# A change to a kernel

A Trainium2 kernel in Tile. Each change is traced through the code before it is run; then its result is given, and at the end why.

## The inputs

From the reference program:

~~~python
D_MODEL = 1024
BATCH = 1
SEQ = 512
DEPTH = 2
GRID_W = 64
CTX_LEN = 256
A_GROUPS = 4
A_GROUP_DIM = 128
A_WIDTH = A_GROUPS * A_GROUP_DIM
B_WIDTH = 512
CONV_WIDTH = 31
CONV_PAD = (CONV_WIDTH - 1) // 2
AB_IN = A_WIDTH + 2 * B_WIDTH
AB_MIX = A_WIDTH + B_WIDTH
C_HEADS = 4
C_KV_HEADS = 2
C_GROUP = C_HEADS // C_KV_HEADS
C_HEAD_DIM = 128
C_WIDTH = C_HEADS * C_HEAD_DIM
C_KV_WIDTH = C_KV_HEADS * C_HEAD_DIM
D_HEADS = 4
D_NOPE = 128
D_ROPE = 64
D_V = 128
Q_LORA = 384
KV_LORA = 256
D_WIDTH = D_HEADS * D_V
CD_IN = C_WIDTH + 2 * C_KV_WIDTH + Q_LORA + KV_LORA + D_ROPE
CD_SPLITS = [C_WIDTH, C_WIDTH + C_KV_WIDTH, C_WIDTH + 2 * C_KV_WIDTH,
             C_WIDTH + 2 * C_KV_WIDTH + Q_LORA, C_WIDTH + 2 * C_KV_WIDTH + Q_LORA + KV_LORA]
CD_MIX = C_WIDTH + D_WIDTH
Q_BLOCK = 128
ROPE_THETA = 10000.0
N_GROUPS = 4
EXPERTS_PER_GROUP = 8
N_EXPERTS = N_GROUPS * EXPERTS_PER_GROUP
TOP_K = 2
EXPERT_FF = 512
EXPERT_BLOCK = 128
N_MOD = 6
RMS_EPS = 1e-6
DEPTH_2 = 1
def setup_inputs(seed=0):
    out = dict(first_inputs(seed))
    for name, value in second_inputs(seed + 1).items():
        if name != "x":
            out[name + "_2"] = value
    return out
def setup_inputs(seed=0):
    import zlib
    import numpy as np
    out = dict(_drawn_inputs(seed))
    spreads = {}
    factors = {'ctx': 4.233,
     'norm_mix_g': 3.633,
     'conv_b': 6.257,
     'conv_norm_g': 4.451,
     'q_norm_g': 8.0,
     'k_norm_g': 8.0,
     'cq_norm_g': 8.0,
     'ckv_norm_g': 8.0,
     'w_uq': 2.687,
     'router_grp_b': 5.963,
     'router_exp_b': 7.002,
     'norm_ffn1_2': 2.935,
     'norm_mix_2': 4.056,
     'cmp_pe_k_2': 8.0,
     'cmp_pe_v_2': 3.309,
     's5_a_re_2': 64.0,
     's5_a_im_2': 17.019,
     's5_log_dt_2': 20.285,
     's5_b_re_2': 29.726,
     's5_b_im_2': 32.011,
     's5_c_re_2': 31.025,
     's5_c_im_2': 31.909,
     's5_b_glu_2': 64.0,
     'norm_ffn2_2': 3.22,
     'norm_ple_2': 52.584}
    for name, (base, spread) in spreads.items():
        noise = np.random.default_rng([zlib.crc32(name.encode()), seed]).standard_normal(out[name].shape)
        drawn = base * np.exp(spread * noise) if base else spread * noise
        out[name] = jnp.asarray(drawn.astype(out[name].dtype))
    for name, factor in factors.items():
        out[name] = (out[name] * factor).astype(out[name].dtype)
    return out
~~~

## The kernel

This version passes the check below. Parts that the changes do not touch are left out, as marked.

~~~python
from contextlib import ExitStack
from itertools import chain
import numpy as np
import concourse.bass as bass
import concourse.tile as tile
import concourse.bacc as bacc
from concourse import mybir
from concourse.bass_utils import run_bass_kernel_spmd
DT = mybir.dt
F32 = DT.float32
F32R = DT.float32r
BF = DT.bfloat16
# ... lines 13 to 17 left out
L, CL, T, D = 512, 256, 768, 1024
KD = 8
CH = 1024
EPS = 1e-6
AX = mybir.AxisListType
NE = 32
NX = 15
FIRST = (2, 2)
MANY = (8, 4)
Q_LORA, KV_LORA = 384, 256
BIG = 1 << 20
SEGS = [(0, 512), (512, 256)]
class Split:
    def __init__(self, hi, lo):
        self.hi, self.lo = hi, lo
    def __getitem__(self, ix):
        return Split(self.hi[ix], self.lo[ix])
class Tiles:
    def __init__(self, n, first):
        self.n, self.parts = n, [first]
# ... lines 38 to 42 left out
class Kernel:
    def __init__(self, tc, A):
        self.tc, self.nc, self.A = tc, tc.nc, A
        self.n = 0
        self.live = []
        self.fenced, self.behind, self.last_raw, self.in_turn = 0, [], None, False
        self.pe_turn, self.pe_last = False, None
    def uid(self, s):
        self.n += 1
        return f"{s}_{self.n}"
    def spread(self, g):
        if g is not None and next(g, self) is not self:
            self.live.append(g)
    def tick(self):
        self.live = [g for g in self.live if next(g, self) is not self]
# ... lines 58 to 71 left out
    def split_tile(self, pool, shape, tag, bufs=None):
        kw = {} if bufs is None else {"bufs": bufs}
        return Split(pool.tile(shape, F32R, name=self.uid(tag + "h"), tag=tag + "h", **kw),
                     pool.tile(shape, F32R, name=self.uid(tag + "l"), tag=tag + "l", **kw))
    def turn_of(self, rings):
        at = rings[0][2][0] % sum(r[1] for r in rings)
        rings[0][2][0] += 1
        for pool, n, _, *tag in rings:
            if at < n:
                return (pool, *tag)
            at -= n
    def raw(self, src, queue=None):
        pool, *tag = self.turn_of(self.rings)
        t = pool.tile([128, CH], F32, name=self.uid("raw"), tag=(tag or ["raw"])[0])
# ... lines 86 to 91 left out
        with ExitStack() as st:
            ins = self.behind.pop(0) if self.behind else None
# ... lines 94 to 110 left out
    def fence(self):
        self.fenced = 3
    def blocks(self, src):
        total = src.shape[1]
        for o in range(0, total, CH):
            n = min(CH, total - o)
            w = self.weight(src[:, o:o + n])
            for b in range(0, n, 128):
                yield w[:, b:b + 128]
# ... lines 120 to 125 left out
        mm(ps, a.hi, b.hi, start=start, stop=False)
        mm(ps, a.hi, b.lo, start=False, stop=False)
        mm(ps, a.lo, b.hi, start=False, stop=stop)
# ... lines 129 to 132 left out
        return self.psum.tile([128, 512], F32, name=self.uid("ps"), tag=tag, bufs=self.banks[tag])
    def linear(self, blocks, X, kt, nt, segs, evac, lead=0, prek=None, each=None):
        nt = list(nt)
        while nt:
            ns, nt = (nt[:lead], nt[lead:]) if lead else (nt[:1], nt[1:])
            pss = [[self.bank() for _ in segs] for _ in ns]
# ... lines 139 to 146 left out
            lead = 0
# ... lines 148 to 163 left out
        ps = self.bank(tag)
# ... lines 165 to 179 left out
    def rows(self, r, q, tag="mm"):
        nc, n = self.nc, q.shape[-1]
        for o in range(0, n, 4):
# ... lines 183 to 185 left out
            nc.scalar.activation(r[:, 128 * o:128 * (o + c)], ps[:, :128 * c], AF.Copy)
    def normed(self, dst, k, x, r, segs, gains, shifts, pool):
        nc = self.nc
        t = pool.tile([128, x.shape[-1]], F32, name=self.uid("nt"), tag="tmp", bufs=2)
        for i, (o, c) in enumerate(segs):
            s = slice(o, o + c)
            nc.vector.scalar_tensor_tensor(t[:, s], x[:, s], gains[i], r[:, s], op0=ALU.mult, op1=ALU.mult)
            hi, lo = dst.hi[:, k, s], dst.lo[:, k, s]
            if shifts is None:
                nc.scalar.activation(hi, t[:, s], AF.Copy)
                nc.vector.tensor_tensor(lo, t[:, s], hi.bitcast(F32), ALU.subtract)
            else:
                nc.scalar.activation(hi, t[:, s], AF.Identity, bias=shifts[i])
                nc.vector.scalar_tensor_tensor(lo, t[:, s], shifts[i], hi.bitcast(F32),
                                               op0=ALU.add, op1=ALU.subtract)
    def gained(self, dst, k, x, gain):
        self.nc.scalar.activation(dst.hi[:, k], x, AF.Copy, scale=gain)
        self.nc.vector.scalar_tensor_tensor(dst.lo[:, k], x, gain, dst.hi[:, k].bitcast(F32), op0=ALU.mult, op1=ALU.subtract)
    def setup(self, ctx):
        tc, nc, A = self.tc, self.nc, self.A
# ... lines 206 to 209 left out
        self.wrings = [(pool("wsp", 3), 3, [0])]
# ... lines 211 to 220 left out
        self.gcol = cst.tile([128, 10, 8], F32, name="gcol")
        nc.gpsimd.dma_start(self.gcol, A["gcol"])
# ... lines 223 to 230 left out
        for l, n in enumerate(FIRST):
# ... lines 232 to 237 left out
    def right(self, name):
        st = ExitStack()
        return st, st.enter_context(self.tc.tile_pool(name=self.uid(name), bufs=1, side="right", reuse_waits="tile"))
    def open_x(self, ctx, n):
        st, self.xp = self.right("xp")
# ... lines 243 to 249 stand in the diff
    def load_x(self):
        self.X = self.xp.tile([128, KD, T], F32, name="X", tag="X")
        for k in range(KD):
            self.nc.sync.dma_start(self.X[:, k], self.A["xT"][:, k])
    def mod_start(self, pool):
        nc, A = self.nc, self.A
# ... lines 256 to 268 left out
    def mod_parts(self, l, a, b, step=1):
# ... lines 270 to 272 left out
        ps = self.bank("mod")
        for i, n in enumerate(ns):
# ... lines 275 to 281 left out
            yield
        t = self.mp.tile([128, 512], F32, name=self.uid("modt"), tag="fold")
        nc.scalar.activation(t, ps, AF.Copy)
        p2 = self.bank()
        for b in range(4):
            nc.tensor.matmul(p2[:, 2 * m * b:2 * m * b + 2 * m], t[:, 128 * b:128 * b + 128], self.sel[:, :2 * m],
                             start=True, stop=True)
        v = lambda u: u[:, l].rearrange("p (n b) j -> p b n j", b=4)[:, :, a:a + step * (m - 1) + 1:step]
        nc.vector.tensor_tensor(v(self.mod), p2[:, :8 * m].rearrange("p (b n j) -> p b n j", b=4, j=2),
# ... lines 291 to 295 left out
    def gain(self, pool, l, part, g, ks=slice(0, 8)):
        n = ks.stop - ks.start
        t = pool.tile([128, n, 2], F32, name=self.uid("gain"))
        self.nc.vector.scalar_tensor_tensor(t, self.mod[:, l, part * 8 + ks.start:part * 8 + ks.stop], 1.0,
                                            self.gcol[:, g, ks].unsqueeze(2).to_broadcast([128, n, 2]),
                                            op0=ALU.add, op1=ALU.mult)
        return t
    def conv(self, pool, groups, taps, out, U, cw, cb, ready):
        nc, V = self.nc, self.nc.vector
        n = 0
        w = U.shape[2] - 30
        for g in groups:
            while ready[0] <= g:
                yield
# ... lines 310 to 334 left out
    def mixer0(self):
        tc, nc, A = self.tc, self.nc, self.A
        V = nc.vector
        with ExitStack() as st:
# ... lines 339 to 398 left out
            W = self.blocks(A["w_in_ab"])
# ... lines 400 to 440 left out
            W = self.blocks(A["w_out_ab"])
            W = chain([next(W) for _ in range(16)], W)
# ... lines 443 to 469 left out
        V = self.nc.vector
        tt = v.shape[1]
        m = pool.tile([128, tt], F32, name=name + "m")
        V.tensor_reduce(m, v, axis=AX.X, op=ALU.max)
# ... lines 474 to 478 left out
        V.tensor_reduce(i, t, axis=AX.X, op=ALU.min)
# ... lines 480 to 483 left out
        nc, V = self.nc, self.nc.vector
# ... lines 485 to 489 left out
        ps = self.bank()
# ... lines 491 to 496 left out
    def router(self, l, lt, pool, p2, n_tok):
        nc = self.nc
        V = nc.vector
        tt = n_tok // 128
# ... lines 501 to 512 left out
        m1, i1, o1 = self.first_max(pool, es, 8, "a")
        V.scalar_tensor_tensor(es, o1, -1e30, es, op0=ALU.mult, op1=ALU.add)
        m2, i2, o2 = self.first_max(pool, es, 8, "b")
        ex = mk("ex", tt)
# ... lines 517 to 529 left out
        ps = self.bank()
# ... lines 531 to 536 left out
        V.tensor_reduce(rg, eg, axis=AX.X, op=ALU.add)
        V.reciprocal(rg, rg)
        den = mk("den", tt)
        V.tensor_scalar(den, ex, 1.0, None, op0=ALU.add)
# ... lines 541 to 551 left out
        V.tensor_reduce(pos, ox, axis=AX.X, op=ALU.add)
# ... lines 553 to 555 left out
    def places(self, l, pool, tt):
        V = self.nc.vector
        oh, pos, _, cnt = self.choice
# ... lines 559 to 565 left out
        V.tensor_reduce(rank, gt, axis=AX.X, op=ALU.add)
        oxr, rk = mk("ox", tt, 2, NE), mk("rk", tt, 2)
        V.tensor_tensor(oxr, oh, rank.unsqueeze(1).unsqueeze(1).to_broadcast([128, tt, 2, NE]), ALU.mult)
        V.tensor_reduce(rk, oxr, axis=AX.X, op=ALU.add)
        g, gi, odd, slot = mk("g", tt, 2), mk("gi", 2, tt, 2, dt=I32), mk("odd", 2, tt, 2), mk("slot", tt, 2)
        V.tensor_scalar(g, rk, float(n1), 0.0, op0=ALU.subtract, op1=ALU.max)
# ... lines 572 to 583 left out
        V.scalar_tensor_tensor(g, g, 128.0, pos, op0=ALU.add, op1=ALU.is_le)
        V.scalar_tensor_tensor(slot, odd[:, 0], 64.0, pos, op0=ALU.mult, op1=ALU.add)
        V.scalar_tensor_tensor(slot, g, float(BIG), slot, op0=ALU.mult, op1=ALU.add)
# ... lines 587 to 589 left out
        V = self.nc.vector
# ... lines 591 to 595 left out
        V.tensor_reduce(f, gt, axis=AX.X, op=ALU.add)
# ... lines 597 to 602 left out
        V.scalar_tensor_tensor(self.cap, self.cap, 128.0, light, op0=ALU.add, op1=ALU.add)
# ... lines 604 to 612 left out
        V = nc.vector
        tt = n_tok // 128
        n, m = rhs.shape[-1] // 3, rhs.shape[-1]
        ps = self.bank()
# ... lines 617 to 633 left out
        nc, V = self.nc, self.nc.vector
# ... lines 635 to 645 left out
        V.tensor_tensor_scan(pos, one, ok, 0.0, op0=ALU.mult, op1=ALU.add)
# ... lines 647 to 655 left out
        at = f("xat", 1)
        V.memset(at, 0.0)
        self.more = (lst, xl, at)
    def overflow(self, l, n_tok, h2d, Yd, p2, x):
        tc, nc = self.tc, self.nc
        V = nc.vector
        tt = n_tok // 128
        lst, xl, at = self.more
        oh, pos, v3, _ = self.choice
        nb = nc.values_load(xl[:, 0:1], min_val=0, max_val=NX)
# ... lines 666 to 706 left out
    eys = 2
    ahead = (24, 24)
    def moe(self, l, n_tok, fg, side_work):
        tc, nc, A = self.tc, self.nc, self.A
        V = nc.vector
        X = self.X
        tt = n_tok // 128
        segs = [s for s in SEGS if s[0] < n_tok]
        h2d = self.dram.tile([n_tok, D], F32, name=f"h2d{l}")
        Yd = self.dram.tile([2 * n_tok, D], F32, name=f"yd{l}")
        with ExitStack() as st:
# ... lines 718 to 721 left out
            with ExitStack() as st1:
                self.rings.append((st1.enter_context(tc.tile_pool(name=f"raw{l}", bufs=self.more_raw[l], reuse_waits="tile")), self.more_raw[l], None))
                wsp, n = self.wrings[0][:2]
                self.rings += [(wsp, n, None, "wh"), (wsp, n, None, "wl")]
                with ExitStack() as st2:
                    p2 = st2.enter_context(tc.tile_pool(name=f"moeh{l}", bufs=1, reuse_waits="tile"))
# ... lines 728 to 776 left out
                    def token_major():
                        for t in range(tt):
                            i = 0 if t < 4 else 1
                            for b in range(2):
                                hr = p2.tile([128, 512], F32, name=self.uid("hr"), tag="hr", bufs=self.hrs)
# ... lines 782 to 786 left out
                                if self.xshift is not None:
                                    nc.scalar.activation(hr, ps, AF.Copy, scale=q[:, t:t + 1])
                                elif 2 * t + b < self.quick:
                                    V.scalar_tensor_tensor(hr, ps, q[:, t:t + 1], sh, op0=ALU.mult, op1=ALU.add)
                                else:
                                    nc.scalar.activation(hr, ps, AF.Copy, scale=q[:, t:t + 1])
                                    nc.gpsimd.tensor_tensor(hr, hr, sh, ALU.add)
                                put_back.append(nc.sync.dma_start(h2d[128 * t:128 * t + 128, 512 * b:512 * b + 512], hr).ins)
                    self.router(l, lt, pool, p2, n_tok)
                    oh, pos, v3, _ = self.choice
                    n1 = FIRST[l] + MANY[l]
                    nb = 1 + MANY[l] + (NE - n1) // 2
                    def lists(name, one_hot, place, bufs):
                        n = one_hot.shape[-1]
                        rhs = p2.tile([128, tt, 2, 3 * n + n % 2], F32R, name=name + "rhs")
# ... lines 802 to 806 left out
                        return self.slots(pool, p2, place, rhs, n_tok, name, bufs)
                    one, place, none = [p2.tile([128, tt, 2], F32, name=x) for x in ("fone", "fplace", "fnone")]
# ... lines 809 to 814 left out
                    self.behind = [None] * self.ahead[l] + put_back[1::2]
                    with tc.issue_after(self.tok_last):
                        placed = self.places(l, p2, tt)
                    later = lists("s", *placed, 4)
                    self.order_list(l, pool, p2)
                    srow, stok, swt = [lambda b, x=x, y=y: y[:, b - 1:b] if b else x for x, y in zip(first, later)]
                turn = [0]
                for i in range(nb - 1 - MANY[l]):
# ... lines 823 to 826 left out
                with ExitStack() as st2:
                    p2 = st2.enter_context(tc.tile_pool(name=f"moee{l}", bufs=1, reuse_waits="tile"))
                    xg = [xg0] + [p2.tile([128, D], F32, name=f"xg{i}") for i in (1, 2)]
                    ex = []
                    self.in_turn = True
                    def start(e):
                        x = xg[e % 3]
                        nc.gpsimd.indirect_dma_start(
                            out=x, out_offset=None, in_=h2d,
                            in_offset=bass.IndirectOffsetOnAxis(ap=stok(turn[e]), axis=0),
                            bounds_check=n_tok - 1, oob_is_err=False)
                        ex.append(self.expert(p2, l, [self.ranked_expert(l, r) for r in ranks(turn[e])], x))
                        next(ex[e])
                    def put(e, y):
                        ysc.append(nc.gpsimd.indirect_dma_start(
                            out=Yd, out_offset=bass.IndirectOffsetOnAxis(ap=srow(turn[e]), axis=0),
                            in_=y, in_offset=None, bounds_check=2 * n_tok - 1, oob_is_err=False))
                        for s in ysc[:-1]:
# ... lines 845 to 867 stand in the diff
                    def add_rows():
                        Yv = Yd.rearrange("(t p j) d -> t p j d", p=128, j=2)
                        ys = []
                        for t in range(tt):
                            ys.append(p2.tile([128, 2, D], F32, name=self.uid("yr"), tag="yr", bufs=2))
                            nc.gpsimd.dma_start(ys[t], Yv[t])
                        yield
                        for t, y in enumerate(ys):
                            V.tensor_tensor(y[:, 0], y[:, 0], y[:, 1], ALU.add)
                            for b in range(2):
# ... lines 878 to 881 left out
                                for k in range(4):
                                    xs = X[:, 4 * b + k, 128 * t:128 * t + 128]
                                    V.scalar_tensor_tensor(xs, ps[:, 128 * k:128 * k + 128], self.mcol(l, 5, 4 * b + k, 0 if t < 4 else 1),
# ... lines 885 to 891 stand in the diff
                    nc.gpsimd.memset(xg[2], 0.0)
                    for e in range(nb):
                        if e == 0:
                            with tc.issue_after(last.ins), tc.issue_after(after_q):
                                next(ex[e])
                        else:
                            if e == own[1]:
                                self.hook, self.pe_turn = (1, rows), True
                            next(ex[e])
                        if e + 1 < nb:
                            start(e + 1)
# ... lines 903 to 910 stand in the diff
                                if e == own[0]:
                                    next(rows)
                        next(ex[e])
                        if e == 2:
                            with tc.issue_after(self.split_last):
                                self.extra(pool)
                            z = p2.tile([128, 2, D], F32, name="zero", tag="yr", bufs=2)[:, 0]
                            nc.gpsimd.memset(z, 0.0)
                            for i in own:
                                put(i, z)
                        if e == self.pause:
                            self.overflow(l, n_tok, h2d, Yd, p2, xg[(e + 2) % 3])
                            self.pe_last = None
# ... lines 924 to 936 stand in the diff
                        self.pe_turn = False
                        return adds
                    sums = [self.bank() for _ in segs]
                    x2 = []
                    for k in adds:
                        if k % 2 == 0:
                            x2 += list(p2.tile([128, 2, D], F32, name=self.uid("x2"), tag="yr", bufs=2).rearrange("p a b -> a p b"))
# ... lines 944 to 956 stand in the diff
        if self.hook:
            for _ in range(self.hook[0]):
                next(self.hook[1], None)
    def pe(self, f, *a, **kw):
        with ExitStack() as st:
            if self.pe_turn and self.pe_last:
                st.enter_context(self.tc.issue_after(self.pe_last))
            i = f(*a, **kw).ins
        self.pe_last = i
        return i
    def group_sums(self, banks, lhs, xs, segs, j):
        for ps, (o, c) in zip(banks, segs):
            for g, x in enumerate(xs):
                self.pe(self.nc.tensor.matmul, ps[32 * g:32 * g + 32, :c], lhs(4 * j + g), x[:, o:o + c], start=j == 0, stop=j == 1,
                        tile_position=(0, 32 * g))
    def group_cols(self, pool, banks, segs, m, ps, tag, bufs):
        nc = self.nc
        sel = pool.tile([128, m], F32, name="qsel")
        for i in range(m):
# ... lines 976 to 985 stand in the diff
        return w.rearrange("(p k) f -> p k f", p=128)
    def expert(self, pool, l, es, x, queue=None):
        nc = self.nc
        mm = lambda *a, **kw: self.pe(nc.tensor.matmul, *a, **kw)
        XT = pool.tile([128, KD, 128], F32, name=self.uid("xt"), tag="xt", bufs=2)
        xv = x.rearrange("p (d k) -> p k d", k=KD)
        for b in range(2):
# ... lines 993 to 996 left out
            if self.xshift is not None:
                self.split_last = nc.vector.tensor_tensor(d, v, self.xshift[:, 4 * b:4 * b + 4].unsqueeze(2).to_broadcast([128, 4, 128]),
                                                          ALU.add).ins
            elif b:
                self.split_last = nc.vector.tensor_copy(d, v).ins
            else:
                nc.scalar.activation(d, v, AF.Copy)
        yield
        parts = [(slice(0, 128), {})] if len(es) == 1 else [(slice(c, c + 64), {"tile_position": (0, c)}) for c in (0, 64)]
        h = pool.tile([128, 512], F32, name=self.uid("eh"), tag="eh", bufs=2)
        for name in ("exp_w_gate", "exp_w_up"):
            ps = self.bank()
            wv = [self.ew(name, l, e) for e in es]
            for c in range(4):
                ws = [self.raw(v[:, 2 * c:2 * c + 2], queue) for v in wv]
                for k in range(2):
                    for (s, kw), w in zip(parts, ws):
                        mm(ps[s], XT[:, 2 * c + k, s], w[:, 512 * k:512 * k + 512],
                           start=c == 0 and k == 0, stop=c == 3 and k == 1, **kw)
                self.hooked()
# ... lines 1017 to 1020 left out
            yield
        HT = pool.tile([128, 4, 128], F32, name=self.uid("ht"), tag="ht", bufs=2)
        ps = self.bank("tp")
# ... lines 1024 to 1027 left out
        pss = [self.bank("dn") for _ in range(2)]
        wv = [self.ew("exp_w_down", l, e) for e in es]
        for k in range(4):
            ws = [self.raw(v[:, k], queue) for v in wv]
# ... lines 1032 to 1037 stand in the diff
        for b in range(2):
            self.nc.scalar.activation(y[:, 512 * b:512 * b + 512], pss[b], AF.Copy, scale=wt)
        return y
    def rope_into(self, pool, x, cos, sin, half, tag="sw"):
        nc = self.nc
        sw = pool.tile([128, L], F32, name=self.uid("sw"), tag=tag, bufs=2)
        for b in range(0, 128, half):
            nc.scalar.activation(sw[b:b + half], x[b ^ half:(b ^ half) + half], AF.Copy)
# ... lines 1046 to 1048 left out
    def part_norm(self, pool, xs, gains, width):
# ... lines 1050 to 1052 left out
        for i, x in enumerate(xs):
# ... lines 1054 to 1066 left out
    def attention(self, ctx, sums):
        tc, nc, A = self.tc, self.nc, self.A
        V = nc.vector
        X = self.X
# ... lines 1071 to 1073 left out
        with ExitStack() as st:
            pa = st.enter_context(tc.tile_pool(name="at", bufs=1, reuse_waits="tile"))
            new_k = lambda tag="kc", bufs=2, p=pa: self.split_tile(p, [128, T], tag, bufs)
            new_v = lambda tag="vc", bufs=2, p=pa: self.split_tile(p, [128, 6, 128], tag, bufs)
            K2, V2 = [new_k() for _ in range(2)], [new_v() for _ in range(2)]
            CQ = self.split_tile(pa, [128, 3, L], "cq")
            CKV = self.split_tile(pa, [128, 2, T], "ckv")
            KR = self.split_tile(pa, [128, T], "kr")
            hg = pa.tile([128, 7], F32, name="hg")
            nc.gpsimd.dma_start(hg, A["hgain"])
            with ExitStack() as s2:
# ... lines 1085 to 1087 left out
                self.rows(r, self.rsq(sums[:, 0], D))
                ga = self.gain(ph, 1, 1, 1)
                H = self.split_tile(ph, [128, KD, T], "H")
# ... lines 1091 to 1093 left out
                W = self.blocks(A["w_in_cd"])
# ... lines 1095 to 1197 left out
            with ExitStack() as s2:
# ... lines 1199 to 1205 left out
                self.X = X = self.xp.tile([128, 12, L], F32, name="X", tag="X")
# ... lines 1207 to 1211 left out
                self.linear(self.blocks(A["w_out_cd"]), MS, KD, range(8), [(0, L)], res, lead=2,
                            prek=lambda k: self.split(MS[:, k], M[:, k]))
    def attend(self, pool, dst, scale, qk, V):
        nc = self.nc
        for hf in range(2):
            PT = self.split_tile(pool, [128, 6, 256], "pt", 3)
            for t in range(2):
# ... lines 1219 to 1221 left out
                for i in range(2):
                    ops = qk(qs, slice(384 * i, 384 * i + 384))
                    for j, (a, b) in enumerate(ops):
# ... lines 1225 to 1231 left out
                nc.scalar.activation(P, P, AF.Copy, scale=mx[:, 3:4])
# ... lines 1233 to 1243 left out
    def norm_rows(self, dst):
        q = self.rsq(self.acc_sums(L), D)
        self.rows(dst, q)
        return q
    def right_h(self, ctx):
        st, pool = self.right("hp")
        ctx.callback(st.close)
        return self.split_tile(pool, [128, KD, L], "H")
    late = 4
    def final_rows(self, dst, dst2, sums):
        V = self.nc.vector
        s = self.small.tile([128, 2, 4], F32, name="fs")
        V.tensor_copy(s, sums[:, :8].rearrange("p (t m) -> p m t", m=2))
        r1 = self.rsq(s[:, 0], D)
        t = self.small.tile([128, 4], F32, name="fr")
        V.tensor_tensor(t, s[:, 1], r1, ALU.mult)
        V.tensor_tensor(t, t, r1, ALU.mult)
        r2 = self.rsq(t, D)
        V.tensor_tensor(r2, r2, r1, ALU.mult)
        self.rows(dst2, r2)
        self.rows(dst, r1)
    def ffn(self, g, w13, w2, adds=None):
        tc, nc, A, X = self.tc, self.nc, self.A, self.X
        V = nc.vector
        with ExitStack() as st:
            self.psums(st, **(dict(mm=8) if adds is None else dict(mm=5, tp=2, sm=1)))
            pool = st.enter_context(tc.tile_pool(name=self.uid("ffn"), bufs=1, reuse_waits="tile"))
            H = self.right_h(st)
            G = Tiles(16, self.split_tile(pool, [128, 16, L], "G"))
            r = self.acc[:, :L]
            gn = self.gcol[:, g]
            sl = ExitStack()
            if adds is not None:
# ... lines 1277 to 1283 stand in the diff
                nc.gpsimd.tensor_tensor(gs[:, :, 1], self.gcol[:, 4], self.gcol[:, 4], ALU.mult)
                sums = self.bank("sm")
                squares = []
            pend = {}
            def made(k):
                next(adds)
                self.gained(H, k, X[:, k, :L], gn[:, k:k + 1])
                x2 = lead.tile([128, L], F32, name=self.uid("x2"), tag="x2", bufs=4)
                nc.scalar.activation(x2, X[:, k, :L], AF.Square)
# ... lines 1293 to 1303 stand in the diff
                self.gained(H, k, X[:, k, :L], gn[:, k:k + 1])
                if k == self.late:
                    self.norm_rows(r)
            def each(n):
                if n == 0 and adds is not None:
# ... lines 1309 to 1318 stand in the diff
                    V.tensor_tensor(s, ps, r, ALU.mult)
                    nc.scalar.activation(s, s, AF.Silu)
                    pend[0] = s
                else:
                    s = pend[0]
# ... lines 1324 to 1333 stand in the diff
                    self.drain()
            else:
                self.linear(W, H, KD, range(2, 32), [(0, L)], evac)
            G.more(self.split_tile(st.enter_context(tc.tile_pool(name=self.uid("ffn"), bufs=1, reuse_waits="tile")), [128, 6, L], "G2"))
            self.linear(W, H, KD, range(32, 44), [(0, L)], evac)
# ... lines 1339 to 1341 left out
            self.linear(self.blocks(A[w2]), G, 22, range(8), [(0, L)], res)
    def cmul(self, orr, oi, ar, ai, br, bi, t, eng=None):
        tt = (eng or self.nc.vector).tensor_tensor
# ... lines 1345 to 1351 left out
        nc, V = self.nc, self.nc.vector
# ... lines 1353 to 1356 left out
        V.tensor_scalar(k, y, 1.4426950408889634, 12582912.0, op0=ALU.mult, op1=ALU.add)
# ... lines 1358 to 1365 left out
        V.tensor_scalar(k, k, 127.0, None, op0=ALU.add)
        V.tensor_copy(ki, k)
        V.tensor_scalar(ki, ki, 23, None, op0=ALU.logical_shift_left)
# ... lines 1369 to 1373 left out
        nc, V = self.nc, self.nc.vector
# ... lines 1375 to 1394 left out
    def s5_params(self):
        nc, A, p = self.nc, self.A, self.s5p
        V = nc.vector
# ... lines 1398 to 1400 left out
        are, aim = par[:, 0], par[:, 1]
# ... lines 1402 to 1405 left out
        ex = self.exp_exact(p, x2, "ex")
# ... lines 1407 to 1415 left out
        V.tensor_tensor(pw[:, 0, 1], ex[:, 0], co[:, 0], ALU.mult)
        V.tensor_tensor(pw[:, 1, 1], ex[:, 0], si[:, 0], ALU.mult)
# ... lines 1418 to 1425 left out
        yield
# ... lines 1427 to 1443 left out
        yield
# ... lines 1445 to 1451 left out
        for m in range(1, 6):
            yield
# ... lines 1454 to 1462 left out
    def s5_tables(self, pool):
        nc = self.nc
        V, P = nc.vector, nc.gpsimd
# ... lines 1466 to 1476 left out
        P.memset(Bd, 0.0)
        for h in range(2):
# ... lines 1479 to 1484 stand in the diff
            f = lambda i: pw[:, i, :, t4].rearrange("p k t -> p t k").unsqueeze(3).to_broadcast([128, 4, 9, 16])
            g = lambda i: bc[:, 2 + i, t4].unsqueeze(2).to_broadcast([128, 4, 9, 16])
            self.cmul(VV[:, 0], VV[:, 1], g(0), g(1), f(0), f(1), tv, P)
# ... lines 1488 to 1493 stand in the diff
            ps = self.bank()
            for i in range(2):
# ... lines 1496 to 1499 left out
            nc.scalar.activation(KA[:, 112:], ps[:, :128], AF.Copy)
            nc.sync.dma_start(kd[q], KA)
            yield
            for hf in range(2):
                ts = slice(4 * q + 2 * hf, 4 * q + 2 * hf + 2)
                WT = mk("WT", 2, 2, 8, 16)
# ... lines 1506 to 1511 stand in the diff
                    for t in range(2):
                        c = 256 * i + 128 * t
                        nc.tensor.transpose(ps[:, c:c + 128], WT[:, i, t].rearrange("p j i -> p (j i)"), self.ident)
                WO = mk("WO", 512)
                nc.scalar.activation(WO, ps, AF.Copy)
                nc.sync.dma_start(wd[q, :, hf], WO)
    def s5(self, pool, U, YT):
        tc, nc = self.tc, self.nc
        V, P, D = nc.vector, nc.gpsimd, nc.sync
# ... lines 1521 to 1534 left out
        yield
        for q in range(4):
# ... lines 1537 to 1548 left out
            nc.scalar.activation(R.rearrange("p i t c -> p (i t c)"), ps, AF.Copy)
            yield
# ... lines 1551 to 1557 left out
            yield
# ... lines 1559 to 1564 left out
            for h in range(2):
                r = slice(64 * h, 64 * h + 64)
                nc.scalar.activation(S[r, :, :, h, 1:].rearrange("p i t c -> p (i t) c"),
                                     sn[r].rearrange("p i t c -> p (i t) c"), AF.Copy)
            yield
# ... lines 1570 to 1585 left out
        nc, V, P = self.nc, self.nc.vector, self.nc.gpsimd
# ... lines 1587 to 1602 left out
        self.nc.scalar.activation(dst.hi, src, AF.Copy, scale=f)
        self.nc.vector.scalar_tensor_tensor(dst.lo, src, f, dst.hi.bitcast(F32), op0=ALU.mult, op1=ALU.subtract)
    def s5_out(self, pool, YT, MS):
        nc, V = self.nc, self.nc.vector
        YS = self.split_tile(pool, [128, 4, L], "ys")
# ... lines 1608 to 1617 left out
        nc, A = self.nc, self.A
        V = nc.vector
# ... lines 1620 to 1636 left out
        nc, A = self.nc, self.A
        V = nc.vector
        ps = self.bank("cp")
# ... lines 1640 to 1648 left out
        ps = self.bank("cp")
# ... lines 1650 to 1653 left out
        ps = self.bank("cp")
# ... lines 1655 to 1667 left out
    def mixer2(self):
        tc, nc, A = self.tc, self.nc, self.A
        V = nc.vector
        X = self.X
        ud = self.dram.tile([512, 512], F32, name="ud")
        with ExitStack() as st:
            with ExitStack() as s1:
# ... lines 1675 to 1686 left out
                with ExitStack() as s2:
# ... lines 1688 to 1722 left out
                    W = self.blocks(A["w_in_2"])
# ... lines 1724 to 1732 left out
                    pss = [self.bank() for _ in range(4)]
# ... lines 1734 to 1770 left out
        V = self.nc.vector
# ... lines 1772 to 1813 left out
        V, mm = nc.vector, nc.tensor.matmul
# ... lines 1815 to 1881 left out
        tc, nc, A = self.tc, self.nc, self.A
        V = nc.vector
        X = self.X
# ... lines 1885 to 1917 left out
    def run(self):
        tc = self.tc
        with ExitStack() as ctx:
# ... lines 1921 to 1926 left out
            adds = self.moe(1, L, 3, self.s5_params())
# ... lines 1928 to 1946 left out
def arrays(i):
    f = np.float32
    a = {}
    xt = np.concatenate([i["x"][0], i["ctx"][0]], axis=0).T
# ... lines 1951 to 2056 left out
def kernel(**inputs):
    a = arrays(inputs)
    nc = bacc.Bacc("TRN2", target_bir_lowering=False, num_devices=1)
    A = {k: nc.dram_tensor(k, v.shape, F32, kind="ExternalInput").ap() for k, v in a.items()}
    A["out_0_dram"] = nc.dram_tensor("out_0_dram", (128, KD, L), F32, kind="ExternalOutput").ap()
# ... lines 2062 to 2066 left out
~~~

## The check

Each version is built for the chip and then run in the instruction-level simulator with its race detector on. The run must end, and the outputs must be finite and agree with the reference within bounds. A version can fail by a data race, a semaphore race, a deadlock, NaN or inf, wrong values, a read of memory that it has not written, or a refusal by the build. The simulator fills memory that was never written with NaN and refuses most reads of bytes that still belong to an earlier tile. Tile gives a tile its slot at its first write; tiles of one tag take their slots in the order in which the code first writes them, while other ready work may be reordered; a deadlock over slots is found when the kernel is built. The race detector takes semaphore waits and drains, with what follows from them, as order. Queue order serves between TensorE's matmuls and transposes, except in the row-tile case below; on another engine it does not order a compute instruction's write after an earlier compute instruction's read, whatever the distance. It also counts as data races, when nothing orders them, two engines on one PSUM bank and 32-partition quadrant, reads included; two matmuls from different row tiles of one tiling mode into one bank and quadrant; and two Pool instructions in which different Q7 cores both read or both write the same 16 partitions, the cores being counted from each operand's start partition. A wait on an engine's compute instruction covers its earlier compute instructions. Most reads of SBUF or PSUM bytes last written under another tensor's name are refused, padding included.

## Change 1, to the kernel above

~~~diff
--- before.py
+++ after.py
@@ -243,7 +243,8 @@
         s2, p = self.right("rt")
         self.rwg = p.tile([128, n, KD, 36], F32, name="rwg")
         self.rwc = p.tile([128, n, 36], F32, name="rwc")
-        self.own = p.tile([128, L], F32R, name="own") if n == 1 else None
+        self.own = p.tile([128, L], F32R, name="own", tag="own") if n == 1 else None
+        self.rtp = p
         st.callback(s2.close)
         self.close_x, self.close_rt = st.close, s2.close
         ctx.callback(st.close)
@@ -845,23 +846,30 @@
                             tc.declare_no_dep(ysc[-1].ins, s.ins, reason="distinct rows")
                     toks = self.acc[:, :n_tok]
                     nc.gpsimd.iota(toks, pattern=[[1, n_tok]], base=0, channel_multiplier=0, allow_small_or_imprecise_dtypes=True)
-                    def own_parts(e, pss, own):
+                    def own_parts(e, pss, hot):
                         w = swt(turn[e])
-                        YS = self.split_tile(self.turn_of(self.wrings)[0] if is_last else p2, [128, CH], "w" if is_last else "ys", None if is_last else 1)
+                        if e == own[0]:
+                            YS = self.split_tile(p2, [128, CH], "ys", 1)
+                        elif len(segs) == 1:
+                            YS = self.split_tile(self.turn_of(self.wrings)[0], [128, CH], "w")
+                        else:
+                            YS = Split(*[p2.tile([128, CH], F32R, name=self.uid("ys"), tag="xt", bufs=2) for _ in (1, 2)])
                         for b in range(2):
                             o = slice(512 * b, 512 * b + 512)
                             nc.scalar.activation(YS.hi[:, o], pss[b], AF.Copy, scale=w)
                             V.scalar_tensor_tensor(YS.lo[:, o], pss[b], w, YS.hi[:, o].bitcast(F32), op0=ALU.mult, op1=ALU.subtract)
                         tokf = p2.tile([128, 1], F32, name=self.uid("tokf"), tag="tokf", bufs=2)
                         V.tensor_copy(tokf, stok(turn[e]))
-                        V.tensor_scalar(own, toks, tokf, None, op0=ALU.is_equal)
-                        return YS, own
-                    def add_own(YS, own):
+                        V.tensor_scalar(hot, toks, tokf, None, op0=ALU.is_equal)
+                        return YS, hot
+                    def add_own(*blocks):
+                        parts = [(y, hot) for YS, hot in blocks for y in (YS.hi, YS.lo)]
                         for k in range(KD):
                             for i, (o, c) in enumerate(segs):
                                 ps = self.bank("tp")
-                                for j in (YS.hi, YS.lo):
-                                    self.pe(nc.tensor.matmul, ps[:, :c], j[:, 128 * k:128 * k + 128], own[:, o:o + c], start=j is YS.hi, stop=j is YS.lo)
+                                for j, (y, hot) in enumerate(parts):
+                                    self.pe(nc.tensor.matmul, ps[:, :c], y[:, 128 * k:128 * k + 128], hot[:, o:o + c],
+                                            start=j == 0, stop=j == len(parts) - 1)
                                 xs = X[:, k, o:o + c]
                                 V.scalar_tensor_tensor(xs, ps[:, :c], self.mcol(l, 5, k, i), xs, op0=ALU.mult, op1=ALU.add)
                             yield k
@@ -885,7 +893,6 @@
                                                            xs, op0=ALU.mult, op1=ALU.add)
                                 yield
                     own = range(nb - 2, nb)
-                    is_last = False
                     rows = add_rows()
                     start(0)
                     last = V.memset(xg[1], 0.0)
@@ -903,8 +910,7 @@
                         if e:
                             pss = next(ex[e - 1])
                             if e == own[1]:
-                                o1 = self.own or p2.tile([128, n_tok], F32R, name="own", tag="own")
-                                adds = add_own(*own_parts(e - 1, pss, o1))
+                                mine = own_parts(e - 1, pss, self.own or p2.tile([128, n_tok], F32R, name="own", tag="ey", bufs=self.eys))
                                 self.hook = (2 if tt > 4 else 1, rows)
                             else:
                                 put(e - 1, self.rows_of(p2, pss, swt(turn[e - 1])))
@@ -924,13 +930,17 @@
                         if e >= 4:
                             for _ in range(2):
                                 next(side_work, None)
-                    for _ in chain(rows, adds, side_work):
+                    for _ in chain(rows, side_work):
+                        pass
+                    later_adds = len(segs) == 1
+                    adds = add_own(mine) if later_adds else iter(())
+                    self.hook = (2, adds)
+                    pss = next(ex[nb - 1])
+                    for _ in adds:
                         pass
                     self.hook = None
-                    pss = next(ex[nb - 1])
-                    is_last = later_adds = len(segs) == 1
-                    o1 = self.own if later_adds else p2.tile([128, n_tok], F32R, name="own2", tag="own")
-                    adds = add_own(*own_parts(nb - 1, pss, o1))
+                    last = own_parts(nb - 1, pss, self.own or p2.tile([128, n_tok], F32R, name="own2", tag="ey", bufs=self.eys))
+                    adds = add_own(last) if later_adds else add_own(mine, last)
                     self.in_turn = False
                     del self.rings[1:]
                     if later_adds:
@@ -944,13 +954,12 @@
                         a = nc.scalar.activation(x2[k][:, :n_tok], X[:, k, :n_tok], AF.Square)
                         if k % 4 == 3:
                             self.group_sums(sums, lambda k: self.ones.to_broadcast([128, 32]), x2[k - 3:], segs, k // 4)
-                    self.tail = [a.ins]
-                    self.fence()
                     self.pe_turn = False
                     ps = self.bank()
-                    self.group_cols(p2, sums, segs, 1, ps, "eh", 2)
+                    a = self.group_cols(p2, sums, segs, 1, ps, "eh", 2)
                     s = self.cst.tile([128, 1, tt], F32, name=self.uid("sums"))
-                    V.tensor_copy(s[:, 0], ps[:, :tt])
+                    self.tail = [a, V.tensor_copy(s[:, 0], ps[:, :tt]).ins]
+                    self.fence()
         return s
     hook = None
     def hooked(self):
@@ -976,10 +985,11 @@
             nc.vector.tensor_reduce(sel[:, i:i + 1], self.ident[:, i:128:32], axis=AX.X, op=ALU.add)
         for b, (o, c) in zip(banks, segs):
             t = pool.tile([128, 512], F32, name=self.uid("qs"), tag=tag, bufs=bufs)
-            nc.scalar.activation(t[:, :c], b[:, :c], AF.Copy)
+            a = nc.scalar.activation(t[:, :c], b[:, :c], AF.Copy).ins
             for i in range(0, c, 128):
                 q = m * ((o + i) // 128)
                 nc.tensor.matmul(ps[:, q:q + m], t[:, i:i + 128], sel, start=True, stop=True)
+        return a
     def ew(self, name, l, e):
         w = self.A[name]
         w = w[l, e] if isinstance(e, int) else w[l, e].rearrange("a d f -> (a d) f")
@@ -1032,6 +1042,7 @@
             for b in range(2):
                 for (s, kw), w in zip(parts, ws):
                     mm(pss[b][s], HT[:, k, s], w[:, 512 * b:512 * b + 512], start=k == 0, stop=k == 3, **kw)
+            self.hooked()
         yield pss
     def rows_of(self, pool, pss, wt):
         y = pool.tile([128, D], F32, name=self.uid("ey"), tag="ey", bufs=self.eys)
@@ -1277,7 +1288,7 @@
                 lead = sl.enter_context(tc.tile_pool(name="ffnl", bufs=1, reuse_waits="tile"))
                 gn = lead.tile([128, KD], F32, name="gg")
                 V.tensor_tensor(gn, self.gcol[:, 4], self.gcol[:, 5], ALU.mult)
-                r0 = lead.tile([128, L], F32, name="r0")
+                r0 = []
                 gs = lead.tile([128, KD, 32], F32, name="gs")
                 nc.gpsimd.memset(gs, 0.0)
                 nc.gpsimd.memset(gs[:, :, 0], 1.0)
@@ -1293,11 +1304,15 @@
                 squares.append(x2)
             def summed(k):
                 if k % 4 == 3:
+                    self.pe_turn = True
                     self.group_sums([sums], lambda k: gs[:, k], squares[k - 3:k + 1], [(0, L)], k // 4)
+                    self.pe_turn = False
             def prek(k):
                 if adds is not None:
                     for j in ([0, 1] if k == 0 else [k + 1] if k + 1 < KD else []):
                         made(j)
+                    if k == KD - 1:
+                        ahead.extend(next(W) for _ in range(8))
                     if k:
                         summed(k - 1)
                     return
@@ -1309,10 +1324,13 @@
                     summed(KD - 1)
                     ps = self.bank("tp")
                     self.group_cols(lead, [sums], [(0, L)], 2, ps, "x2", 4)
-                    self.final_rows(r0, r, ps)
-                    for j in range(KD):
-                        x = X[:, j, :L]
-                        V.scalar_tensor_tensor(x, x, self.gcol[:, 4, j:j + 1], r0, op0=ALU.mult, op1=ALU.mult)
+                    r0.append(self.rtp.tile([128, L], F32, name="r0", tag="own"))
+                    self.final_rows(r0[0], r, ps)
+            def normed_x():
+                for j in range(KD):
+                    yield
+                    x = X[:, j, :L]
+                    V.scalar_tensor_tensor(x, x, self.gcol[:, 4, j:j + 1], r0[0], op0=ALU.mult, op1=ALU.mult)
             def evac(n, o, c, ps):
                 if n % 2 == 0:
                     s = pool.tile([128, L], F32, name=self.uid("fs"), tag="tmp", bufs=2)
@@ -1324,10 +1342,12 @@
                     V.tensor_tensor(s, ps, s, ALU.mult)
                     V.tensor_tensor(s, s, r, ALU.mult)
                     self.split(G[:, n // 2], s)
-            W = self.blocks(A[w13])
+            W, ahead = self.blocks(A[w13]), []
             self.linear(W, H, KD, range(2), [(0, L)], evac, lead=2, prek=prek, each=each)
             sl.close()
+            W = chain(ahead, W)
             if adds is not None:
+                self.spread(normed_x())
                 with ExitStack() as s1:
                     self.spread(self.s5_tables(s1.enter_context(tc.tile_pool(name="s5t", bufs=1, reuse_waits="tile"))))
                     self.linear(W, H, KD, range(2, 32), [(0, L)], evac)
@@ -1479,6 +1499,7 @@
             r = slice(64 * h, 64 * h + 64)
             P.tensor_copy(Bd[r, :, :, 16 * h:16 * h + 16], B[r])
         yield
+        yield
         for q in range(4):
             t4 = slice(4 * q, 4 * q + 4)
             VV = mk("VV", 2, 4, 9, 16)
@@ -1488,6 +1509,7 @@
             P.tensor_scalar(VV[:, 1], VV[:, 1], -1.0, None, op0=ALU.mult)
             for i in range(2):
                 nc.sync.dma_start(vd[q, :, 4 * i:4 * i + 4], VV[:, i, :, 1:9].rearrange("p t k o -> p t (k o)"))
+            yield
             yield
             KA = mk("KA", 240)
             P.memset(KA[:, :112], 0.0)
@@ -1506,6 +1528,7 @@
                 f = lambda i: pwr[:, i, :, ts].rearrange("p k t -> p t k").unsqueeze(3).to_broadcast([128, 2, 8, 16])
                 g = lambda i: B[:, i, ts].unsqueeze(2).to_broadcast([128, 2, 8, 16])
                 self.cmul(WT[:, 0], WT[:, 1], g(0), g(1), f(0), f(1), tv[:, 0:2, 0:8], P)
+                yield
                 yield
                 ps = self.bank()
                 for i in range(2):
~~~

### Trace

1. Hunks in order.
- `open_x`: `own` gets tag "own"; `self.rtp` keeps its pool.
- `own_parts`/`add_own`: the second own block takes "w" (one segment) or two "xt" slots; `add_own` takes several blocks.
- Loop: own[0]'s parts are kept in `mine`; for two segments the one-hot goes in tag "ey".
- Loop end: `add_own(mine)` runs from the hook during the last down projection (one segment), or jointly with `last` (two).
- `tail`/`fence` move after `group_cols`, which now returns an instruction.
- `hooked()` is added to each down step.
- ffn: `r0` moves to `rtp` tag "own"; `group_sums` runs under `pe_turn`; 8 blocks are fetched ahead; the X scaling becomes `normed_x`.
- `s5_tables`: three more yields.

2. Names. `own_parts` now needs `own` as the range, so the parameter is `hot`. `own = range(nb - 2, nb)` is assigned before any call. `last` is rebound only after the loop, and `last.ins` is read only at e == 0. `add_own(*blocks)` receives (YS, hot) tuples. `is_last` has no remaining printed reader. Names hold.

3. Layer 1 (n_tok 512, one segment). nb = 1+4+(32-6)/2 = 18, own = 16, 17. At e = 17, `own_parts(16)` writes "ys" and `self.own`. Does `own_parts(17)` overwrite `self.own` while block 16 still needs it? `add_own(mine)` yields 8 times; four down steps at 2 each give 8, and `for _ in adds: pass` finishes it before `own_parts(nb - 1, ...)` is emitted. The second write is then an ordinary write-after-read on one tile, for which Tile makes the wait. Closed.

4. Layer 0 (n_tok 768, two segments). nb = 1+8+11 = 20, own = 18, 19. YS of 18 is in "ys". YS of 19 takes two "xt" tiles of 1024*4 = 4096 bytes, the size of XT [128, 8, 128]. Are both slots releasable? XT of 18 and 19 are last read by gate and up matmuls, emitted before `pss = next(ex[nb - 1])`. No later XT is created in this pool. Closed.

5. Tag "ey", bufs 2: the one-hots are 768*4 = 3072 bytes, against 4096 for `rows_of` tiles. The hot of 18 takes one slot once an earlier scatter ends, `own2` takes the other. Could another "ey" tile come between and need the hot's slot? `put(e - 1, ...)` is skipped at e = own[1], and afterwards no expert is put. `overflow` could, but its place is `self.pause`, a left-out value; it writes Yd, which `next(rows)` loads at e = own[0], so its natural place is earlier. Nothing printed puts it between.

6. Accumulation in layer 0: parts are hi, lo of 18, then hi, lo of 19; start at j = 0, stop at j = 3, one "tp" bank, 512 or 256 columns. The Trainium skill's PSUM page has the first matmul clear the bits and the rest add; the group stays open without another start in that bank. The sum equals the two former additions. `iter(())` in the hook is harmless because `hooked` uses `next(..., None)`.

7. Hook in down steps. At e = own[1] the hook is (1, rows), so the down projection of own[0] now advances rows. Can rows need something that this projection makes? Yd loads wait on scatters of experts up to own[0]-1 and on the zero puts at e == 2; own[0] is never scattered. Rows read X, "yr" and their own banks. With `pe_turn` the PE chain follows emission order, and each link depends only on earlier emissions. No cycle. Before own[1] the hook is None.

8. Adds inside the last down projection: `tp` matmuls lie between `dn` matmuls. A `tp` slot frees when VectorE's `scalar_tensor_tensor` has read it, and that needs X after rows, which `chain(rows, side_work)` has already emitted. No `dn` result is awaited. Closed.

9. `tail`: `a` from `group_cols` is already `.ins`, and the tensor_copy has `.ins` taken. The reader of `tail` is left out; it was already a list, and here it goes from one entry to two. No printed line contradicts it.

10. ffn x2 ring, bufs 4. `made(4)` is emitted at prek(3), and `summed(3)` at prek(4) after `made(5)`. So the fifth square waits for group_sums on squares 0 to 3. Now group_sums also follows `pe_last`, the add_own matmul of k = 5. Does that matmul wait on the fifth square? It needs YS, `own` and a `tp` slot, the slot freed by the VectorE addition for an earlier k; none reads x2. The cycle does not form. `summed(7)` follows the adds of k = 7 likewise.

11. Fetch ahead. CH = 1024 gives 8 blocks of 128 per weight tile. The lead of 2 uses 16 blocks, two of the three "w" slots; YS of `last` holds the third. At prek(7), `next(W)` wants the third slot. `made(7)` ran at prek(6), so every reader of YS is already emitted. Its matmuls wait for nothing in the new weight. Whether the lead's 16 blocks are drawn before the k loop is in left-out lines; if they were drawn one by one, the order would break. The order of `blocks` is a plain column walk and `lead` holds both outputs' banks, which fits drawing them first; mixer0 draws 16 ahead too. `chain(ahead, W)` then restores the order for range(2, 32) and range(32, 44). With `adds` None, `ahead` is empty.

12. `r0` in `rtp`, tag "own", one slot, 2048 bytes both ways. First written in `each(0)`, after all add_own reads of `self.own`. `rows` covers 4 blocks of 128, so 512 columns are written under the name r0 before `normed_x` reads. Could the pool be shut first? `right_h` opened H on the same side above it, and H lives to the end of ffn.

13. `normed_x`: `spread` takes it to its first yield, ticks do one j each, and it is finished by the `drain()` before `G2`. X's residual use comes in the final linear, after. All `gained` and Square reads of X precede in emission, so Tile orders them. `r0` outlives `sl.close()`, being outside `lead`. `s5_tables`' extra yields delay work only.

14. Weighing. No printed line leads to a failure. The riskiest new access is the third weight tile over the slot of YS, closed by `made(7)` at prek(6) preceding `if k == KD - 1`; next is `r0` over `own`. Remaining doubt lies in left-out lines of `linear`, `pause` and `tail`. The version is forecast to pass.

Verdict before the run: it passes the check (chance of passing: 77 in 100).

### Result

The version passed the check. It also gave the right result on a Trainium2 chip.

## Why change 1 passed

A near version deadlocked:

~~~text
DeadlockException: Deadlock detected!
Tile raw_1234_6482 (needed by I-6483, InstDMACopy from kernel.py::97) is waiting for a slot of tag 'raw' of pool 'wraw' (bufs=5); all of that tag's slots are held by raw_1177_6019, raw_1199_6177, raw_1211_6266, raw_1217_6325, raw_1228_6414.
Tile ys_1124_5811 (needed by I-5813, InstActivation from kernel.py::859) is waiting for a slot of tag 'xt' of pool 'moee0' (bufs=2); all of that tag's slots are held by ys_1096_5688, ys_1097_5689.
If the tiles on a line above must be live at the same time, raise bufs= for their tag or give some of them another tag.
  line 2085, in kernel: with tile.TileContext(nc, schedule_with_timeline_sim=True) as tc:
~~~

From that version to this one:

~~~diff
--- before.py
+++ after.py
@@ -847,5 +847,5 @@
                     toks = self.acc[:, :n_tok]
                     nc.gpsimd.iota(toks, pattern=[[1, n_tok]], base=0, channel_multiplier=0, allow_small_or_imprecise_dtypes=True)
-                    def own_parts(e, pss, own):
+                    def own_parts(e, pss, hot):
                         w = swt(turn[e])
                         if e == own[0]:
@@ -861,13 +861,13 @@
                         tokf = p2.tile([128, 1], F32, name=self.uid("tokf"), tag="tokf", bufs=2)
                         V.tensor_copy(tokf, stok(turn[e]))
-                        V.tensor_scalar(own, toks, tokf, None, op0=ALU.is_equal)
-                        return YS, own
+                        V.tensor_scalar(hot, toks, tokf, None, op0=ALU.is_equal)
+                        return YS, hot
                     def add_own(*blocks):
-                        parts = [(y, own) for YS, own in blocks for y in (YS.hi, YS.lo)]
+                        parts = [(y, hot) for YS, hot in blocks for y in (YS.hi, YS.lo)]
                         for k in range(KD):
                             for i, (o, c) in enumerate(segs):
                                 ps = self.bank("tp")
-                                for j, (y, own) in enumerate(parts):
-                                    self.pe(nc.tensor.matmul, ps[:, :c], y[:, 128 * k:128 * k + 128], own[:, o:o + c],
+                                for j, (y, hot) in enumerate(parts):
+                                    self.pe(nc.tensor.matmul, ps[:, :c], y[:, 128 * k:128 * k + 128], hot[:, o:o + c],
                                             start=j == 0, stop=j == len(parts) - 1)
                                 xs = X[:, k, o:o + c]
~~~

The tightest place is layer 0 (`moee0`), where both own blocks are added together: `add_own(mine, last)` reads hi and lo of both in one accumulation. Four YS tiles are therefore live at once, and tag "xt" has two slots. The version works because `if e == own[0]:` sends the first block to tag "ys" and only the second block takes "xt".

That test needs `own` to be `range(nb - 2, nb)`. The near version's signature was `def own_parts(e, pss, own)`, so inside it `own` was the one-hot tile. `own[0]` was then a piece of that tile, and the comparison with `e` did not hold. With two segments both blocks fell to the `else` branch.

The message shows this: both "xt" slots are held by `ys_1096_5688` and `ys_1097_5689`, the first pair, while `ys_1124_5811` waits for one. The first pair is freed only after the matmuls that also need the second pair, so nothing can move. The full "raw" ring on the other line is likely fallout. Renaming the parameter to `hot` restores the closure's `own`. The rename inside `add_own` is harmless, since `own` is not used there as the range. The rule comes from Python scoping in the code and the slot counts in the message.

The trace in hindsight. The forecast was right. Steps 2 and 4 decided it: "`own_parts` now needs `own` as the range, so the parameter is `hot`", and block 18 in "ys", block 19 in two "xt" tiles. Step 4 asked only whether XT frees the slots; it did not count the four YS tiles that the joint add keeps live. The recounts hold: 20 and 18 turns, 8 adds over four down steps, 3072 and 4096 bytes, 8 blocks per weight tile. Steps 5 (`self.pause`), 9 (the reader of `tail`) and 11 (when `linear` draws its blocks) rested on left-out lines; the pass shows that none of these fails in this check. The chip's right result is separate evidence.

To carry over. When a helper's branch comes to test a closure variable, check that no parameter of the helper has that name; then count the tiles that a joint accumulation keeps live against the slots of the tag each branch picks.
